# A change to a kernel

A Trainium2 kernel in raw Bass. Each change is traced through the code before it is run; then its result is given, and at the end why.

## The inputs

From the reference program:

~~~python
D_MODEL = 1024
BATCH = 1
SEQ = 512
DEPTH = 2
CHUNK = 64
N_MIXERS = 4
MIX_WIDTH = D_MODEL
GROUP_WIDTH = MIX_WIDTH // N_MIXERS
N_HEADS = 4
HEAD_DIM = GROUP_WIDTH // N_HEADS
CONV_WIDTH = 4
GDN_DK = HEAD_DIM
GDN_DV = HEAD_DIM
DIFF_DH = HEAD_DIM // 2
DIFF_DV = HEAD_DIM
Q_BLOCK = 128
REL_BUCKETS = 32
REL_MAX_DIST = 128
RG_C = 8.0
RG_BLOCKS = N_HEADS
RG_BLOCK_W = GROUP_WIDTH // RG_BLOCKS
GLA_DK = HEAD_DIM // 2
GLA_DV = HEAD_DIM
GLA_RANK = 16
GLA_TAU = 16.0
D_FF = 2816
N_EXPERTS = 8
TOP_K = 2
D_FF_EXPERT = 3584
MOE_BLOCK = 128
N_DENSE = (DEPTH + 1) // 2
N_MOE = DEPTH // 2
EPS = 1e-6
SPLIT_SIZES = (
    N_HEADS * GDN_DK, N_HEADS * GDN_DK, N_HEADS * GDN_DV, N_HEADS * GDN_DV, N_HEADS, N_HEADS,
    N_HEADS * 2 * DIFF_DH, N_HEADS * 2 * DIFF_DH, N_HEADS * DIFF_DV,
    GROUP_WIDTH, GROUP_WIDTH,
    N_HEADS * GLA_DK, N_HEADS * GLA_DK, N_HEADS * GLA_DV, N_HEADS * GLA_DV, GLA_RANK,
)
D_IN = sum(SPLIT_SIZES)
f32 = jnp.float32
~~~

The reference program's inputs, by name, type and shape:

~~~text
x: float32 [1, 512, 1024]
norm_mix: float32 [2, 1024]
w_in: float32 [2, 1024, 3096]
a_conv: float32 [2, 4, 768]
a_A_log: float32 [2, 4]
a_dt_bias: float32 [2, 4]
a_norm: float32 [2, 64]
b_lambda: float32 [2, 4, 32]
b_norm: float32 [2, 64]
rel_bias: float32 [32, 4]
c_conv_w: float32 [2, 4, 256]
c_conv_b: float32 [2, 256]
c_w_a: float32 [2, 4, 64, 64]
c_b_a: float32 [2, 256]
c_w_x: float32 [2, 4, 64, 64]
c_b_x: float32 [2, 256]
c_a_param: float32 [2, 256]
d_w_lr: float32 [2, 16, 128]
d_b_lr: float32 [2, 128]
d_norm: float32 [2, 64]
w_out: float32 [2, 1024, 1024]
norm_ffn: float32 [2, 1024]
ffn_w_gate: float32 [1, 1024, 2816]
ffn_w_up: float32 [1, 1024, 2816]
ffn_w_down: float32 [1, 2816, 1024]
moe_router: float32 [1, 1024, 8]
moe_w_gate: float32 [1, 8, 1024, 3584]
moe_w_up: float32 [1, 8, 1024, 3584]
moe_w_down: float32 [1, 8, 3584, 1024]
norm_final: float32 [1024]
~~~

## The kernel

This version passes the check below. Parts that the changes do not touch are left out, as marked.

~~~python
import math
from contextlib import ExitStack
import numpy as np
import concourse.bass as bass
# ... lines 5 to 10 stand in the diff
P = 128
T = 512
NT = T // P
D = 1024
KD = D // P
# ... lines 16 to 19 left out
NC = T // CH
EPS = 1e-6
NEG = -1e30
FF = 2816
FT = FF // P
# ... lines 25 to 28 left out
PASSES = -(-T // CAP)
SLOTS = [(0, 128), (128, CAP - 128)]
WIDTHS = [96, 112, 128, 144, 160, 176, 192, CAP]
NBANK = 8
# ... lines 33 to 41 left out
PARAMS = [("g_mix", 8), ("g_ffn", 8), ("a_conv", 24), ("c_conv", 8), ("c_cb", 2), ("c_ba", 2), ("c_bx", 2),
# ... lines 43 to 51 left out
CONV_A = ["k0", "k1", "q0", "q1", "v0", "v1"]
# ... lines 53 to 88 left out
PER_LAYER = {"conv_c": 2, "conv_a": 6, "silu_a": 6, "rg_loga": 2, "rg_a": 2, "rg_t": 2, "rg_r": 2, "rg_w": 2, "rg_q": 2,
# ... lines 90 to 93 left out
             "prob": 2 * H * NT, "attn": H * NT, "mix": KD}
# ... lines 95 to 112 left out
def build(nc, a, out, debug=None):
    ctx = ExitStack()
    debug = debug or {}
    stop = debug.get("stop", "end")
    def sb(name, shape, dt=F32):
        return ctx.enter_context(nc.sbuf_tensor(name, shape, dt))
    sems = {}
    def sem(name):
        if name not in sems:
            sems[name] = ctx.enter_context(nc.semaphore(name))
        return sems[name]
# ... lines 124 to 127 left out
    ps = [ctx.enter_context(nc.psum_tensor(f"ps{b}", [P, 512], F32)) for b in range(NBANK)]
    bank_full = [sem(f"bank_full{b}") for b in range(NBANK)]
    bank_free = [sem(f"bank_free{b}") for b in range(NBANK)]
    cst = sb("cst", [P, CW])
    par = sb("par", [P, L, PW])
    gate_w = sb("gate_w", [P, L, 4, P])
    wlr = sb("wlr", [P, L, P])
    router = sb("router", [P, KD, NE])
    bias = sb("bias", [P, H, T])
    lam_in = sb("lam_in", [P, L, 4, 32])
# ... lines 138 to 148 stand in the diff
    def pcol(l, name, j=0, lo=0, hi=P):
        o, _ = POFF[name]
        return par[lo:hi, l, o + j:o + j + 1]
    def m(off, n, width=512):
        v = M[:, off:off + n * width]
        return v.rearrange("p (n w) -> p n w", n=n) if n > 1 else v
# ... lines 155 to 165 left out
    PAD = m(15360, 8, 516)
    pads = {n: i for i, n in enumerate(["xc0", "xc1"] + CONV_A)}
    def pad(n):
        return PAD[:, pads[n], 3:515]
# ... lines 170 to 183 left out
    AT = HT[:, 0:4, :]
    AQ = HT[:, 4:8, :]
# ... lines 186 to 197 left out
    rn = m(6144, 1)
    aS = m(6656, 8, 256)
    BG = pad("xc0")
    gt1, gt2 = pad("xc1"), ggc[:, 0, :]
# ... lines 202 to 207 stand in the diff
    sgb = m(7168, 2)
    xet = m(8192, 8, 256)
    pm = m(10240, 4, 256)
    pt = m(11264, 2)
    yt = m(12288, 8, 256)
    ye = HT[:, 0:4, :].rearrange("p (s a) w -> p s (a w)", s=2)
    gfin = m(8192, 1, 1024)
    gu_w = RING[:, 0:2, :].rearrange("p a (b w) -> p (a b) w", w=2048)
    d_w = RING[:, 2, :].rearrange("p (a w) -> p a w", w=2048)
# ... lines 217 to 237 left out
    toep = nc.dram_tensor("toep", (H, P, 640), F32, kind="Internal").ap()
    spill = nc.dram_tensor("x_spill", (T, D), F32, kind="Internal").ap()
    bk = Banks()
    bk.take(("bias", 0), ("bias", 1))
    ffn_place, ffn_per = bk.loop([(g, w) for g in range(2)
                                  for w in ["g0", "u0", "g1", "u1"] + [f"y{i}" for i in range(8)]])
    ffn_base = None
    for l in range(L):
        bk.take(*[("nT", l, "m", d) for d in range(KD)])
# ... lines 247 to 286 left out
        bk.take(*[("nT", l, "f", d) for d in range(KD)])
        if l == 0:
            ffn_base = list(bk.count)
            ffn_trips = FT // 4
            bk.count = [c + ffn_trips * n for c, n in zip(bk.count, ffn_per)]
            bk.next = 0
            bk.take(*[("f", w) for w in ["g0", "u0", "g1", "u1"] + [f"y{i}" for i in range(8)]])
# ... lines 294 to 298 left out
    epi_place, epi_per = bk.loop([("yt", k) for k in range(4)] + [("o", k) for k in range(8)])
    GT = FTE // 4
    exp_per = [p + GT * g + e for p, g, e in zip(pro_per, grp_per, epi_per)]
# ... lines 302 to 307 stand in the diff
        if part == "pro":
            b, k = pro_place[key]
            return b, turn * exp_per[b] + (moe_base[b] + k)
        if part == "grp":
            b, k = grp_place[key]
            return b, turn * exp_per[b] + trip * grp_per[b] + (moe_base[b] + pro_per[b] + k)
        b, k = epi_place[key]
        return b, turn * exp_per[b] + (moe_base[b] + pro_per[b] + GT * grp_per[b] + k)
    def claim(pe, u):
        b, n = u
        if not isinstance(n, int) or n > 1:
            pe.wait_ge(bank_free[b], n - 1)
        return ps[b]
    def filled(eng, u):
        eng.wait_ge(bank_full[u[0]], u[1])
        return ps[u[0]]
    def evacuated(eng, u):
        eng.wait_ge(bank_free[u[0]], u[1])
# ... lines 326 to 329 left out
    gu_full = [sem(f"gu_full{j}") for j in range(4)]
    d_full = [sem(f"d_full{j}") for j in range(2)]
    GU0 = FT // 4
# ... lines 333 to 347 left out
    block = ctx.enter_context(nc.Block())
    @block.sync
    def _(sp):
# ... lines 351 to 353 left out
        sp.dma_start(M[0:32, 0:640], a["onehot"]).then_inc(sem("rel_in"), 16)
        sp.dma_start(M[0:32, 640:644], a["rel_bias"]).then_inc(sem("rel_in"), 16)
# ... lines 356 to 361 left out
        sp.dma_start(toep, M[0:4, None, 1024:1664].to_broadcast([H, P, 640])).then_inc(sem("toep_out"), 16)
        sp.wait_ge(sem("toep_out"), 16)
        for h in range(H):
            src = bass.AP(tensor=toep.tensor, offset=h * P * 640 + 127, ap=[[639, P], [1, T]])
            sp.dma_start(bias[:, h, :], src).then_inc(sem("bias_in"), 16)
        for l in range(L):
# ... lines 368 to 370 left out
            for n, slot in enumerate(w_slots):
                if l == 0 and n == 0:
                    continue
                if n < 3:
                    if l:
                        sp.wait_ge(bank_full[use(("f", "y7"))[0]], use(("f", "y7"))[1])
# ... lines 377 to 379 left out
                elif n < 7:
                    sp.wait_ge(bank_full[use(w_last(l)[n - 3])[0]], use(w_last(l)[n - 3])[1])
                else:
                    u = use(w_last(l)[n - 3])
                    sp.wait_ge(bank_full[u[0]], u[1])
# ... lines 385 to 393 left out
                sp.wait_ge(sem("spilled"), 16)
            sp.dma_start(X[:], x_dram if l == 0 else spill_v).then_inc(sem("x_back"), 16)
            if stop == f"mix{l}":
# ... lines 397 to 420 stand in the diff
                    break
        if stop == "end":
            sp.wait_ge(sem("counted"), 1)
            n_max = sp.value_load(n_int[0:1, 0:1], min_val=0, max_val=T)
            with sp.Fori(0, PASSES) as p:
                with sp.If(n_max > p * CAP):
                    with sp.Fori(0, NE) as e:
                        turn = p * NE + e
                        with sp.Fori(0, GT) as i:
                            for g in range(2):
                                for f in range(2):
                                    j = 2 * g + f
                                    sp.wait_ge(sem("sg_read"), (turn * GT + i) * 4 + (j + 3))
                                    sp.dma_start(gu_w[:, j, :], a["moe_gu"][e, 4 * i + j]).then_inc(gu_full[j], 16)
                                sp.wait_ge(sem("d_read"), (turn * GT + i) * 2 + (g + 1))
                                sp.dma_start(d_w[:, g, :].rearrange("p (f w) -> p f w", f=2),
                                             a["moe_d"][e, bass.ds(4 * i + 2 * g, 2)].rearrange("f p w -> p f w")).then_inc(d_full[g], 16)
# ... lines 438 to 446 left out
        for name, ap in dumps:
            sp.dma_start(a[name], ap({"MIX": MIX, "X": X, "HT": HT, "M": M, "small": small})).then_inc(sem("dumped"), 16)
# ... lines 449 to 451 left out
    def _(pe):
        mm = nc.tensor.matmul
        def done(ins, u):
            ins.then_inc(bank_full[u[0]], 1)
        def norm_t(l, w, src):
            pe.wait_ge(sem("xn"), NT * nth_norm(l, w) + NT)
            for d in range(KD):
                u = use(("nT", l, w, d))
                bank = claim(pe, u)
                for i in range(NT):
                    ins = nc.tensor.transpose(bank[:, i * P:(i + 1) * P], src[:, i, d * P:(d + 1) * P], ident)
                done(ins, u)
            for d in range(KD):
                evacuated(pe, use(("nT", l, w, d)))
        def setup():
            pe.wait_ge(sem("consts_in"), 16)
            pe.wait_ge(sem("rel_in"), 32)
            for k, (lo, n) in enumerate([(0, 320), (320, 320)]):
                u = use(("bias", k))
                done(mm(claim(pe, u)[0:4, 0:n], M[0:32, 640:644], M[0:32, lo:lo + n], start=True, stop=True), u)
# ... lines 472 to 725 left out
        def weigh(l, h):
# ... lines 727 to 731 left out
            for j in range(NT):
                ins = mm(bank[o:o + HD, j * P:T], vv[:, j, HD * h:HD * h + HD], aT[:, j, j * P:T],
                         start=(j == 0), stop=(j == NT - 1))
            done(ins, u)
        def scan_and_attend(l):
            for n in ("qb0", "qb1", "kb0", "kb1"):
                evacuated(pe, use(("pj", l, n)))
            for n in range(H * NT):
# ... lines 740 to 744 left out
                for c in range(2):
                    r = 64 * (h % 2) + 32 * c
                    u = use(("s", l, h, i, c))
                    done(mm(claim(pe, u)[:, 0:(i + 1) * P], qkb[r:r + 32, h // 2, i * P:(i + 1) * P],
# ... lines 749 to 759 left out
        def out_proj(l):
            pe.wait_ge(sem("mix"), of_layer(l, "mix", KD))
            pe.wait_ge(w_full[1], 16 * (3 * l + 3))
            pe.wait_ge(w_full[2], 16 * (3 * l + 3))
            for i in range(NT):
                for n in range(2):
                    u = use(("wo", l, i, n))
                    bank = claim(pe, u)
                    for k in range(KD):
                        w = RING[:, 1 + k // 4, :].rearrange("p (k c) -> p k c", k=4)
# ... lines 770 to 808 stand in the diff
            bank = claim(pe, u)
            for i in range(NT):
                for k in range(KD):
                    ins = mm(bank[:, 8 * i:8 * i + 8], HT[:, k, i * P:(i + 1) * P], router[:, k, :],
                             start=(k == 0), stop=(k == KD - 1))
# ... lines 814 to 817 left out
            for i in range(NT):
                for j in range(i + 1):
                    ins = mm(bank[:, 8 * i:8 * i + 8], C("ones") if j < i else C("before"), msk[:, j, :],
                             start=(j == 0), stop=(j == i))
            for j in range(NT):
                ins = mm(bank[:, 32:40], C("ones"), msk[:, j, :], start=(j == 0), stop=(j == NT - 1))
            done(ins, u)
        def expert(turn, width):
            pe.wait_ge(sem("onehot"), turn * 4 + 4)
            for k in range(4):
                u = moe_use(turn, ("x", k), "pro")
                bank = claim(pe, u)
                for q in range(2):
                    d = 2 * k + q
                    for i in range(NT):
                        ins = mm(bank[:, 256 * q:256 * q + width], XN[:, i, d * P:(d + 1) * P],
# ... lines 834 to 841 left out
            with pe.Fori(0, GT) as i:
# ... lines 843 to 845 left out
                for g in range(2):
                    for f in range(2):
                        j = 2 * g + f
                        pe.wait_ge(gu_full[j], load * 16 + (16 * gu_before[j] + 16))
                        w = gu_w[:, j, :].rearrange("p (s k c) -> p s k c", s=2, k=KD)
                        u = moe_use(turn, (g, f"gu{f}"), "grp", i)
                        bank = claim(pe, u)
                        for s in range(2):
                            for k in range(KD):
                                ins = mm(bank[:, 256 * s:256 * s + width], w[:, s, k, :], xet[:, k, 0:width],
                                         start=(k == 0), stop=(k == KD - 1))
                        done(ins, u)
                    pe.wait_ge(d_full[g], load * 16 + (16 * d_before[g] + 16))
# ... lines 859 to 894 left out
        def experts():
            pe.wait_ge(sem("counted"), 1)
            n_max = pe.value_load(n_int[0:1, 0:1], min_val=0, max_val=T)
            with pe.Fori(0, PASSES) as p:
                with pe.If(n_max > p * CAP):
                    with pe.Fori(0, NE) as e:
                        turn = p * NE + e
                        n_e = pe.value_load(n_int[0:1, bass.ds(e + 1, 1)], min_val=0, max_val=T)
# ... lines 903 to 930 left out
    def _(act):
        fn = nc.scalar.activation
        step = link(act, "act")
        def free(ins, u):
            ins.then_inc(bank_free[u[0]], 1)
        def inverse_root(dst, tmp, src, scale, signal):
            step(fn(tmp, src, ACT.Ln, scale=scale, bias=EPS))
            fn(dst, tmp, ACT.Exp, scale=-0.5).then_inc(signal, 1)
        def norm(l, w):
# ... lines 940 to 943 left out
            for i in range(NT):
                if w == "f":
                    for n in range(2):
                        evacuated(act, use(("wo", l, i, n)))
# ... lines 948 to 953 stand in the diff
                        scale=pcol(l, "g_mix" if w == "m" else "g_ffn", d)), u)
        def setup():
            act.wait_ge(sem("par_in"), 16)
            for l in range(L):
                o = POFF["c_ap"][0]
                step(fn(su[:, 2 * l:2 * l + 2], par[:, l, o:o + 2], ACT.Abs))
                step(fn(nA[32:36, l:l + 1], pcol(l, "a_al", 0, 32, 36), ACT.Exp))
            step(fn(su[:, 4:8], su[:, 0:4], ACT.Exp, scale=-1.0))
# ... lines 962 to 964 left out
        def tiles(l, *names):
            for n in names:
                u = use(("pj", l, n))
                if n in pads:
                    free(fn(pad(n), filled(act, u)[:], ACT.Copy), u)
                elif n[:2] == "gc":
                    free(fn(ggc[:, int(n[2]), :], filled(act, u)[:], ACT.Gelu_apprx_tanh), u)
                elif n[:2] == "rd":
                    free(fn(srd[:, int(n[2]), :], filled(act, u)[:], ACT.Silu), u)
                elif n[:2] == "ga":
                    free(fn(sga[:, int(n[2]), :], filled(act, u)[:], ACT.Silu), u)
        def silus(l):
            for k, n in enumerate(CONV_A):
                act.wait_ge(sem("conv_a"), of_layer(l, "conv_a", k + 1))
                fn(pad(n), MIX[:, [0, 1, 2, 3, 6, 7][k], :], ACT.Silu).then_inc(sem("silu_a"), 1)
        def rglru(l):
            for w, dst in (("a", rga), ("x", rgx)):
                for p in range(2):
                    u = use(("rg", l, p, w))
                    free(fn(dst[p], filled(act, u)[:], ACT.Sigmoid, bias=pcol(l, "c_b" + w, p)), u)
# ... lines 985 to 989 left out
            for p in range(2):
                fn(rla[p], rga[p], ACT.Exp, scale=-1.0).then_inc(sem("rg_a"), 1)
            for p in range(2):
# ... lines 993 to 995 left out
                fn(rga[p], rga[p], ACT.Exp, scale=-1.0).then_inc(sem("rg_r"), 1)
# ... lines 997 to 999 left out
        def square(l, who, src):
            for p in range(2):
                act.wait_ge(sem(f"raw_{who}"), of_layer(l, f"raw_{who}", p + 1))
                fn(squares[who][p], src[p], ACT.Square).then_inc(sem(f"sq_{who}"), 1)
# ... lines 1004 to 1007 left out
        def head_roots(l, who):
            for p in range(2):
                evacuated(act, use(("hs", l, who, p)))
                fn(squares[who][p], squares[who][p], ACT.Exp, scale=-0.5).then_inc(sem(f"root_{who}"), 1)
        def gla_decay(l):
# ... lines 1013 to 1024 left out
            fn(de1, dD1, ACT.Exp, scale=1.0 / 16).then_inc(sem("d_exp"), 1)
            fn(de2, dD1, ACT.Exp, scale=-1.0 / 16).then_inc(sem("d_exp"), 1)
            fn(deG, dG, ACT.Exp, scale=1.0 / 16).then_inc(sem("d_exp"), 1)
            act.wait_ge(sem("d_dec"), of_layer(l, "d_dec", 2))
            fn(de3, dD2, ACT.Exp, scale=1.0 / 16).then_inc(sem("d_exp"), 1)
# ... lines 1030 to 1035 left out
        def project(l):
# ... lines 1037 to 1055 left out
            for k in range(4):
                evacuated(act, use(("ss", l, k)))
                fn(KQ[:, k, :], KQ[:, k, :], ACT.Exp, scale=-0.5).then_inc(sem("root_kq"), 1)
            head_roots(l, "d")
        def gdn(l):
# ... lines 1061 to 1065 left out
            for w, dst in (("kbg", tok_kbg), ("kd", tok_kd), ("vb", tok_vb)):
                for p in range(2):
                    u = use(("tr", l, w, p))
                    free(fn(dst[:, :, p * P:(p + 1) * P], filled(act, u)[:].rearrange("p (t c) -> p t c", t=NT), ACT.Copy), u)
            for n in range(1, LEVELS):
                for t in range(NT):
# ... lines 1072 to 1077 left out
                    free(fn(Ps[t % 2], filled(act, u)[:], ACT.Copy), u)
        def gdn_scan(l):
            for p in range(2):
                u = use(("w", l, p))
                free(fn(wT[:, p, :], filled(act, u)[:], ACT.Copy), u)
            for k in range(2):
                u = use(("u", l, k))
                free(fn(uu[:, 2 * k:2 * k + 2, :], filled(act, u)[:].rearrange("p (t c) -> p t c", t=2), ACT.Copy), u)
        def scan_and_attend(l):
# ... lines 1087 to 1097 left out
            for p in range(2):
                u = use(("ai", l, p))
                free(fn(MIX[:, p, :], filled(act, u)[:], ACT.Copy), u)
            turn(l, H * NT - 1)
            square(l, "a", [MIX[:, 0, :], MIX[:, 1, :]])
            square(l, "b", [MIX[:, 2, :], MIX[:, 3, :]])
# ... lines 1104 to 1107 left out
        def turn(l, n):
            h, i = n // NT, n % NT
            if i == 0 and h:
                filled(act, use(("ob", l, h - 1)))
# ... lines 1112 to 1137 stand in the diff
        def experts():
            act.wait_ge(sem("counted"), 1)
            n_max = act.value_load(n_int[0:1, 0:1], min_val=0, max_val=T)
            with act.Fori(0, PASSES) as p:
                with act.If(n_max > p * CAP):
                    with act.Fori(0, NE) as e:
                        turn_ = p * NE + e
                        for k in range(4):
                            u = moe_use(turn_, ("x", k), "pro")
                            bank = filled(act, u)
                            for q in range(2):
                                ins = fn(xet[:, 2 * k + q, 0:CAP], bank[:, 256 * q:256 * q + CAP], ACT.Identity,
                                         scale=pcol(1, "g_ffn", 2 * k + q))
                            free(ins, u)
                        for s, (lo, n) in enumerate(SLOTS):
                            u = moe_use(turn_, ("pt", s), "pro")
                            free(fn(pt[0:n, s, :], filled(act, u)[0:n, :], ACT.Copy), u)
                        with act.Fori(0, GT) as i:
                            for g in range(2):
                                for f in range(2):
                                    u = moe_use(turn_, (g, f"gu{f}"), "grp", i)
                                    act.wait_ge(sem("sg_read"), (turn_ * GT + i) * 4 + (2 * g + f + 5))
                                    fn(sgb[:, f, 0:CAP], filled(act, u)[:, 0:CAP], ACT.Silu).then_inc(sem("esilu"), 1)
                        for k in range(4):
# ... lines 1162 to 1164 left out
                            free(fn(ye[0:n, s, half * 512:(half + 1) * 512], filled(act, u)[0:n, :], ACT.Copy), u)
# ... lines 1166 to 1172 left out
        for l in range(L):
# ... lines 1174 to 1178 left out
            if stop == f"mix{l}":
                act.sem_inc(sem("act_end"), 1)
                return
            norm(l, "f")
            if l == 0:
                ffn(l)
                if stop == "ffn0":
                    act.sem_inc(sem("act_end"), 1)
                    return
            else:
                route()
        experts()
    @block.gpsimd
    def _(pool):
        nc.gpsimd.memset(PAD[:, :, 0:3], 0.0).then_inc(sem("pads"), 1)
        pool.wait_ge(sem("bias_in"), 16 * H)
        nc.gpsimd.memset(bias[0:CH, :, T - CH:T], NEG).then_inc(sem("bias_ready"), 1)
        lv = C("levels").rearrange("p (n w) -> p n w", n=LEVELS)
        idb = ident[:, None, :].to_broadcast([P, H, P])
        for l in range(L):
            pool.wait_ge(sem("consts_in"), 16)
            for h in range(H):
                evacuated(pool, use(("kk", l, h)))
            for n in range(LEVELS):
                for t in range(NT):
                    k = n * NT + t
                    if k >= 2:
                        pn, pt_ = (n, t - 2) if t > 1 else (n - 1, t + 2)
# ... lines 1207 to 1212 left out
                    if n == 0:
                        pool.wait_ge(sem("mask_lt"), of_layer(l, "mask_lt", k + 1))
                        nc.gpsimd.tensor_tensor(TT[:, t, :].rearrange("p (h w) -> p h w", h=H), idb, lt,
                                                ALU.subtract).then_inc(sem("tt0"), 1)
# ... lines 1217 to 1219 left out
    def _(dve):
        v = nc.vector
        step = link(dve, "dve")
        def free(ins, u):
            ins.then_inc(bank_free[u[0]], 1)
        def norm(l, w, src, dst):
            if w == "m" and l:
                dve.wait_ge(sem("spilled"), 16)
# ... lines 1228 to 1233 stand in the diff
        def setup():
            dve.wait_ge(sem("consts_in"), 16)
            for k in range(2):
                u = use(("bias", k))
                ins = v.tensor_copy(M[0:4, 1024 + 320 * k:1024 + 320 * k + 320], filled(dve, u)[0:4, 0:320])
# ... lines 1239 to 1241 left out
            dve.sem_inc(sem("rel_rows"), 2)
# ... lines 1243 to 1254 left out
            for l in range(L):
# ... lines 1256 to 1259 left out
                step(v.tensor_tensor(su[:, 28:29], su[:, 21 + 2 * l:22 + 2 * l], su[:, 20 + 2 * l:21 + 2 * l], ALU.subtract))
# ... lines 1261 to 1263 left out
        def conv(l, src, weights, j, dst, b=None, ready=None):
            o = POFF[weights][0] + 4 * j
            w = [par[:, l, o + k:o + k + 1] for k in range(4)]
            s = PAD[:, src, :]
            step(v.tensor_scalar(dst, s[:, 0:512], w[0], b, ALU.mult, *( [ALU.add] if b is not None else [])))
            for k in range(1, 4):
                ins = v.scalar_tensor_tensor(dst, s[:, k:k + 512], w[k], dst, ALU.mult, ALU.add)
# ... lines 1271 to 1274 left out
        def first_tiles(l):
            u = use(("pj", l, "sm"))
            free(v.tensor_copy(sm[:, :], filled(dve, u)[:]), u)
            u = use(("pj", l, "qd"))
            free(v.tensor_scalar(qd, filled(dve, u)[:], 32.0 ** -0.5, None, ALU.mult), u)
            u = use(("pj", l, "kd"))
            free(v.tensor_copy(kd, filled(dve, u)[:]), u)
            if l == 0:
                dve.wait_ge(sem("pads"), 1)
            for p in range(2):
                evacuated(dve, use(("pj", l, f"xc{p}")))
                conv(l, p, "c_conv", p, xcv[p], pcol(l, "c_cb", p), sem("conv_c"))
        def values(l):
            for i in range(NT):
                u = use(("vv", l, i))
                free(v.tensor_copy(vv[:, i, :], filled(dve, u)[:]), u)
        def conv_a(l, *names):
            for n in names:
                k = CONV_A.index(n)
                evacuated(dve, use(("pj", l, n)))
                conv(l, pads[n], "a_conv", k, MIX[:, [0, 1, 2, 3, 6, 7][k], :], None, sem("conv_a"))
        def attention_tiles(l, *names):
            for n in names:
                k = ("qb0", "qb1", "kb0", "kb1").index(n)
                u = use(("pj", l, n))
                src = filled(dve, u)
                if k < 2:
                    free(v.tensor_scalar(qkb[:, k, :], src[:], 32.0 ** -0.5, None, ALU.mult), u)
                else:
                    free(v.tensor_copy(qkb[:, k, :], src[:]), u)
        def rglru(l):
# ... lines 1306 to 1313 left out
            for p in range(2):
# ... lines 1315 to 1319 left out
                v.tensor_tensor(MIX[:, 4 + p, :], rga[p], ggc[:, p, :], ALU.mult).then_inc(sem("mix"), 1)
        def head_norm(l, who, base, g, gatebuf, const=None):
            for p in range(2):
                dve.wait_ge(sem(f"root_{who}"), of_layer(l, f"root_{who}", p + 1))
                o = MIX[:, base + p, :]
                step(v.tensor_tensor(o, o, squares[who][p], ALU.mult))
                if gatebuf is None:
                    ins = v.tensor_scalar(o, o, pcol(l, g), const, ALU.mult, ALU.mult)
                else:
                    ins = v.scalar_tensor_tensor(o, o, pcol(l, g), gatebuf[:, p, :], ALU.mult, ALU.mult)
# ... lines 1330 to 1337 left out
        def gla_decay(l):
# ... lines 1339 to 1342 left out
            v.tensor_scalar(gt1[r, :], sm[r, :], pcol(l, "a_dt", 0, 32, 36), None, ALU.add).then_inc(sem("a_zb"), 1)
# ... lines 1344 to 1346 left out
            v.tensor_tensor(chunks(dD1), chunks(dG), at_token(dG, CH // 2), ALU.subtract).then_inc(sem("d_dec"), 1)
            v.tensor_tensor(chunks(dD2), at_token(dG, CH - 1), chunks(dG), ALU.subtract).then_inc(sem("d_dec"), 1)
# ... lines 1349 to 1386 left out
        def gla_out(l):
            for p in range(2):
# ... lines 1389 to 1393 left out
                dve.sem_inc(sem("raw_d"), 1)
# ... lines 1395 to 1427 left out
        def gdn(l):
            for p in range(2):
# ... lines 1430 to 1432 left out
                v.tensor_tensor(chunks(e3[p]), at_token(gp[p], CH - 1), chunks(gp[p]), ALU.subtract).then_inc(sem("a_d2"), 1)
# ... lines 1434 to 1495 left out
        def scan_end(l):
            for p in range(2):
# ... lines 1498 to 1502 left out
                dve.sem_inc(sem("raw_a"), 1)
        def scan_and_attend(l):
            dve.wait_ge(sem("bias_ready"), 1)
            filled(dve, use(("u", l, 1)))
            for n in range(H * NT):
# ... lines 1508 to 1514 left out
                for c in range(2):
                    u = use(("s", l, h, i, c))
                    free(v.tensor_tensor_reduce(out=sc[:, 2 * s + c, 0:w], in0=filled(dve, u)[:, 0:w],
                                                in1=bias[:, h, T - w:T], scale=1.0, scalar=-3e38, op0=ALU.add,
# ... lines 1519 to 1531 left out
        def gather(l, h):
            u = use(("ob", l, h))
            r = slice(HD * (h % 2), HD * (h % 2) + HD)
            free(v.tensor_copy(MIX[r, 2 + h // 2, :], filled(dve, u)[r, :]), u)
            if h % 2:
                evacuated(dve, u)
                evacuated(dve, use(("ob", l, h - 1)))
                dve.sem_inc(sem("raw_b"), 1)
# ... lines 1540 to 1551 left out
        def residual(l):
            dve.wait_ge(sem("x_back"), 16 * (l + 1))
            for i in range(NT):
                for n in range(2):
                    u = use(("wo", l, i, n))
                    xs = X[:, i, n * 512:(n + 1) * 512]
                    free(v.tensor_tensor(xs, xs, filled(dve, u)[:], ALU.add), u)
# ... lines 1559 to 1588 stand in the diff
        def route():
            u = use(("lg",))
            idx = C("idx").rearrange("p (t e) -> p t e", t=4)
            free(v.tensor_copy(lg, filled(dve, u)[:, 0:32].rearrange("p (t e) -> p t e", t=4)), u)
            evacuated(dve, u)
            def best(src, top, first, onehot):
                step(v.tensor_reduce(top, src, AX.X, ALU.max))
                b = top[:, :, None].to_broadcast([P, 4, 8])
                step(v.tensor_tensor(mtmp, src, b, ALU.not_equal))
# ... lines 1598 to 1603 left out
            step(v.tensor_tensor(e1, m2, m1, ALU.subtract))
            dve.sem_inc(sem("gap"), 1)
# ... lines 1606 to 1622 left out
        def experts():
            dve.wait_ge(sem("counted"), 1)
            n_max = dve.value_load(n_int[0:1, 0:1], min_val=0, max_val=T)
            dve.sem_inc(sem("sg_read"), 6)
            dve.sem_inc(sem("d_read"), 2)
            dve.sem_inc(sem("passed"), 1)
            v.memset(yt[:, :, 0:CAP], 0.0).then_inc(sem("yt_zero"), 1)
            with dve.Fori(0, PASSES) as p:
                with dve.If(n_max > p * CAP):
                    with dve.Fori(0, NE) as e:
# ... lines 1633 to 1640 left out
                        with dve.Fori(0, GT) as i:
                            load = turn * GT + i
                            for g in range(2):
                                for f in range(2):
# ... lines 1645 to 1650 left out
                                    dve.sem_inc(sem("sg_read"), 1)
                                    dve.sem_inc(bank_free[u[0]], 1)
# ... lines 1653 to 1660 left out
                                dve.sem_inc(sem("d_read"), 1)
# ... lines 1662 to 1670 left out
            dve.sem_inc(sem("moe_done"), 1)
# ... lines 1672 to 1677 left out
        for l in range(L):
# ... lines 1679 to 1683 left out
            if stop == f"mix{l}":
                dve.wait_ge(sem("x_back"), 16 * (l + 1))
                dve.sem_inc(sem("dve_end"), 1)
# ... lines 1687 to 1689 left out
            if l == 0:
                ffn(l)
                if stop == "ffn0":
                    dve.sem_inc(sem("dve_end"), 1)
# ... lines 1694 to 1775 left out
~~~

## The check

Each version is built for the chip and then run in the instruction-level simulator with its race detector on. The run must end, and the outputs must be finite and agree with the reference within bounds. A version can fail by a data race, a semaphore race, a deadlock, NaN or inf, wrong values, a read of memory that it has not written, or a refusal by the build. The simulator fills memory that was never written with NaN and refuses most reads of bytes that still belong to an earlier tile. The race detector takes semaphore waits and drains, with what follows from them, as order. Queue order serves between TensorE's matmuls and transposes, except in the row-tile case below; on another engine it does not order a compute instruction's write after an earlier compute instruction's read, whatever the distance. It also counts as data races, when nothing orders them, two engines on one PSUM bank and 32-partition quadrant, reads included; two matmuls from different row tiles of one tiling mode into one bank and quadrant; and two Pool instructions in which different Q7 cores both read or both write the same 16 partitions, the cores being counted from each operand's start partition. A wait on an engine's compute instruction covers its earlier compute instructions. Most reads of SBUF or PSUM bytes last written under another tensor's name are refused, padding included.

## Change 1, to the kernel above

~~~diff
--- before.py
+++ after.py
@@ -5,6 +5,7 @@
 from concourse import mybir
 from concourse.alu_op_type import AluOpType as ALU
 F32 = mybir.dt.float32
+F32R = mybir.dt.float32r
 I32 = mybir.dt.int32
 ACT = mybir.ActivationFunctionType
 AX = mybir.AxisListType
@@ -138,11 +139,18 @@
     small = sb("small", [P, 480])
     n_int = sb("n_int", [P, 1 + NE], I32)
     X = sb("X", [P, NT, D])
-    HT = sb("HT", [P, KD, T])
-    MIX = sb("MIX", [P, KD, T])
     RING = sb("RING", [P, 3, 4096])
     kb_w = sb("kb_w", [P, KD * P])[:]
-    M = sb("M", [P, 19488])
+    with ExitStack() as mixers:
+        HT = mixers.enter_context(nc.sbuf_tensor("HT", [P, KD, T], F32))
+        MIX = mixers.enter_context(nc.sbuf_tensor("MIX", [P, KD, T], F32))
+        M = mixers.enter_context(nc.sbuf_tensor("M", [P, 19488], F32))
+    HTH = sb("HTH", [P, KD, T], F32R)
+    HTL = sb("HTL", [P, KD, T], F32R)
+    ACTR = sb("ACTR", [P, 2, 4, T], F32R)
+    sb("plain", [P, 2048])
+    GUR = sb("GUR", [P, 2, 2, 2048], F32R)
+    DR = sb("DR", [P, 2, 2048], F32R)
     def C(name):
         o, w = COFF[name]
         return cst[:, o:o + w]
@@ -202,6 +210,8 @@
     at = m(0, 2)
     sc = m(2048, 4)
     aT = m(4096, 4)
+    sgf = m(4096, 2)
+    actf = m(5120, 2)
     XN = m(0, 4, 1024)
     junk = m(4096, 1, 1024)
     actb = m(5120, 4)
@@ -302,6 +312,13 @@
     def use(key):
         return bk.uses[key]
     def ffn_use(trip, key):
+        if key[0] == "last":
+            j = key[1] - 1
+            b, k = ffn_place[(j // 2 % 2, f"u{j % 2}")]
+            return b, trip * ffn_per[b] + (ffn_base[b] + k - (ffn_per[b] if j < 0 else 0))
+        if key[0] == "lastd":
+            b, k = ffn_place[(1 - key[1], "y7")]
+            return b, trip * ffn_per[b] + (ffn_base[b] + k - (ffn_per[b] if key[1] == 0 else 0))
         b, k = ffn_place[key]
         return b, trip * ffn_per[b] + (ffn_base[b] + k)
     def moe_use(turn, key, part, trip=None):
@@ -397,24 +414,25 @@
                 break
             filled(sp, use(("wo", l, NT - 1, 1)))
             if l == 0:
-                with sp.Fori(0, FT // 4) as i:
+                for j in range(4):
+                    sp.dma_start(gu_w[:, j, :], a["ffn_gu"][j]).then_inc(gu_full[j], 16)
+                    if j % 2:
+                        g = j // 2
+                        sp.dma_start(d_w[:, g, :].rearrange("p (f w) -> p f w", f=2),
+                                     a["ffn_d"][2 * g:2 * g + 2].rearrange("f p w -> p f w")).then_inc(d_full[g], 16)
+                with sp.Fori(1, FT // 4) as i:
                     for g in range(2):
                         for f in range(2):
                             j = 2 * g + f
-                            b, k = ffn_place[(g, f"u{f}")]
-                            sp.wait_ge(bank_full[b], i * ffn_per[b] + (ffn_base[b] + k - ffn_per[b]))
+                            sp.wait_ge(sem("gu_split"), i * 4 + (j - 3))
                             sp.dma_start(gu_w[:, j, :], a["ffn_gu"][4 * i + j]).then_inc(gu_full[j], 16)
-                        b, k = ffn_place[(g, "y7")]
-                        sp.wait_ge(bank_full[b], i * ffn_per[b] + (ffn_base[b] + k - ffn_per[b]))
+                        sp.wait_ge(sem("d_split"), i * 2 + (g - 1))
                         sp.dma_start(d_w[:, g, :].rearrange("p (f w) -> p f w", f=2),
                                      a["ffn_d"][bass.ds(4 * i + 2 * g, 2)].rearrange("f p w -> p f w")).then_inc(d_full[g], 16)
-                last = FT // 4 - 1
                 for f in range(2):
-                    u = ffn_use(last, (0, f"u{f}"))
-                    sp.wait_ge(bank_full[u[0]], u[1])
+                    sp.wait_ge(sem("gu_split"), FT - 5 + f)
                     sp.dma_start(gu_w[:, f, :], a["ffn_gu"][FT - 2 + f]).then_inc(gu_full[f], 16)
-                u = ffn_use(last, (0, "y7"))
-                sp.wait_ge(bank_full[u[0]], u[1])
+                sp.wait_ge(sem("d_split"), FT // 2 - 2)
                 sp.dma_start(d_w[:, 0, :].rearrange("p (f w) -> p f w", f=2),
                              a["ffn_d"][FT - 2:FT].rearrange("f p w -> p f w")).then_inc(d_full[0], 16)
                 if stop == "ffn0":
@@ -770,39 +788,45 @@
                         ins = mm(bank[:], MIX[:, k, i * P:(i + 1) * P], w[:, k % 4, n * 512:(n + 1) * 512],
                                  start=(k == 0), stop=(k == KD - 1))
                     done(ins, u)
-        def ffn_tile(j, f, ug, uu_):
-            w = gu_w[:, j, :].rearrange("p (s k c) -> p s k c", s=2, k=KD)
+        def split_products(bank, stat, mov, start, stop):
+            mm(bank, stat[0], mov[0], start=start, stop=False)
+            mm(bank, stat[0], mov[1], start=False, stop=False)
+            return mm(bank, stat[1], mov[0], start=False, stop=stop)
+        def ffn_tile(f, ug, uu_):
+            w = GUR[:, f].rearrange("p v (s k c) -> p v s k c", s=2, k=KD)
             for s, u in ((0, ug), (1, uu_)):
                 bank = claim(pe, u)
                 for k in range(KD):
-                    ins = mm(bank[:], w[:, s, k, :], HT[:, k, :], start=(k == 0), stop=(k == KD - 1))
+                    ins = split_products(bank[:], [w[:, 0, s, k, :], w[:, 1, s, k, :]], [HTH[:, k, :], HTL[:, k, :]],
+                                         start=(k == 0), stop=(k == KD - 1))
                 done(ins, u)
         def ffn_down(g, us, n_act):
-            w = d_w[:, g, :].rearrange("p (f c) -> p f c", f=2)
+            w = DR[:].rearrange("p v (f c) -> p v f c", f=2)
             for q in range(0, 8, 4):
                 for f in range(2):
                     if q == 0:
-                        pe.wait_ge(sem("act_ready"), n_act + f)
+                        pe.wait_ge(sem("act_split"), n_act + f)
                     for y in range(q, q + 4):
                         bank = claim(pe, us[y]) if f == 0 else ps[us[y][0]]
                         i, n = y // 2, y % 2
-                        ins = mm(bank[:], actb[:, 2 * g + f, i * P:(i + 1) * P], w[:, f, n * 512:(n + 1) * 512],
-                                 start=(f == 0), stop=(f == 1))
+                        ins = split_products(bank[:], [ACTR[:, v, 2 * g + f, i * P:(i + 1) * P] for v in range(2)],
+                                             [w[:, v, f, n * 512:(n + 1) * 512] for v in range(2)],
+                                             start=(f == 0), stop=(f == 1))
                         if f:
                             done(ins, us[y])
         def ffn(l):
             with pe.Fori(0, FT // 4) as i:
                 for g in range(2):
                     for f in range(2):
-                        pe.wait_ge(gu_full[2 * g + f], i * 16 + 16)
-                        ffn_tile(2 * g + f, f, ffn_use(i, (g, f"g{f}")), ffn_use(i, (g, f"u{f}")))
-                    pe.wait_ge(d_full[g], i * 16 + 16)
+                        pe.wait_ge(sem("gu_split"), i * 4 + (2 * g + f + 1))
+                        ffn_tile(f, ffn_use(i, (g, f"g{f}")), ffn_use(i, (g, f"u{f}")))
+                    pe.wait_ge(sem("d_split"), i * 2 + (g + 1))
                     ffn_down(g, [ffn_use(i, (g, f"y{y}")) for y in range(8)], i * 4 + (2 * g + 1))
             n = FT // 4
             for f in range(2):
-                pe.wait_ge(gu_full[f], 16 * (n + 1))
-                ffn_tile(f, f, use(("f", f"g{f}")), use(("f", f"u{f}")))
-            pe.wait_ge(d_full[0], 16 * (n + 1))
+                pe.wait_ge(sem("gu_split"), 4 * n + f + 1)
+                ffn_tile(f, use(("f", f"g{f}")), use(("f", f"u{f}")))
+            pe.wait_ge(sem("d_split"), 2 * n + 1)
             ffn_down(0, [use(("f", f"y{y}")) for y in range(8)], 4 * n + 1)
         def route():
             u = use(("lg",))
@@ -948,6 +972,11 @@
                 fn(junk, X[:, i, :], ACT.Square, accum_out=ssq[:, i:i + 1]).then_inc(sem("ssq"), 1)
                 act.wait_ge(sem("ssq"), NT * nth_norm(l, w) + i + 1)
             inverse_root(rst, vtmp, ssq, 1.0 / D, sem("rstd"))
+            if w == "f" and l == 0:
+                for d in range(KD):
+                    fn(HTH[:, d, :], filled(act, use(("nT", l, w, d)))[:], ACT.Identity,
+                       scale=pcol(l, "g_ffn", d)).then_inc(sem("ht_high"), 1)
+                return
             for d in range(0, KD, 2):
                 u = use(("nT", l, w, d))
                 free(fn(HT[:, d, :], filled(act, u)[:], ACT.Identity,
@@ -1112,26 +1141,37 @@
             u = use(("at", l, h, i))
             w = (i + 1) * P
             free(fn(aT[:, 0:i + 1, i * P:(i + 1) * P], filled(act, u)[:, 0:w].rearrange("p (j c) -> p j c", j=i + 1), ACT.Copy), u)
-        def ffn_act(ug, k, n, f):
-            if k is not None:
-                act.wait_ge(sem("act_ready"), k)
-            ins = fn(sgb[:, f, :], filled(act, ug)[:], ACT.Silu)
-            free(ins, ug)
+        def gu_high(k, free_use):
+            i, j = k
+            act.wait_ge(gu_full[j % 4], (i + j // 4) * 16 + 16)
+            act.wait_ge(bank_full[free_use[0]], free_use[1])
+            fn(GUR[:, j % 2, 0, :], gu_w[:, j % 4, :], ACT.Copy).then_inc(sem("gu_high"), 1)
+        def d_high(full, g, free_use):
+            act.wait_ge(d_full[g], full)
+            act.wait_ge(bank_full[free_use[0]], free_use[1])
+            fn(DR[:, 0, :], d_w[:, g, :], ACT.Copy).then_inc(sem("d_high"), 1)
         def ffn(l):
+            last = use(("nT", 0, "f", KD - 1))
+            gu_high((0, 0), last)
             with act.Fori(0, FT // 4) as i:
                 for g in range(2):
                     for f in range(2):
                         k = 2 * g + f
-                        if k >= 2:
-                            act.wait_ge(sem("act_ready"), i * 4 + (k - 1))
-                        else:
-                            act.wait_ge(sem("sg_free"), i * 2 + (k + 1))
+                        gu_high((i, k + 1), ffn_use(i, ("last", k)))
+                        act.wait_ge(sem("sg_free"), i * 4 + (k + 1))
                         ug = ffn_use(i, (g, f"g{f}"))
-                        free(fn(sgb[:, f, :], filled(act, ug)[:], ACT.Silu), ug)
+                        free(fn(sgf[:, f, :], filled(act, ug)[:], ACT.Silu), ug)
+                        if f == 0:
+                            d_high(i * 16 + 16, g, ffn_use(i, ("lastd", g)))
+            n = FT // 4
             for f in range(2):
-                act.wait_ge(sem("act_ready"), 4 * (FT // 4) - 1 + f)
+                if f == 0:
+                    gu_high((n, 1), ffn_use(n - 1, (1, "u1")))
+                act.wait_ge(sem("sg_free"), 4 * n + f + 1)
                 u = use(("f", f"g{f}"))
-                free(fn(sgb[:, f, :], filled(act, u)[:], ACT.Silu), u)
+                free(fn(sgf[:, f, :], filled(act, u)[:], ACT.Silu), u)
+                if f == 0:
+                    d_high(16 * (n + 1), 0, ffn_use(n - 1, (1, "y7")))
         def route():
             act.wait_ge(sem("gap"), 1)
             fn(w2, e1, ACT.Exp).then_inc(sem("gap_exp"), 1)
@@ -1228,6 +1268,13 @@
             for i in range(NT):
                 dve.wait_ge(sem("rstd"), nth_norm(l, w) + 1)
                 v.tensor_scalar(dst[:, i, :], src[:, i, :], rst[:, i:i + 1], None, ALU.mult).then_inc(sem("xn"), 1)
+            if w == "f" and l == 0:
+                for d in range(KD):
+                    u = use(("nT", l, w, d))
+                    dve.wait_ge(sem("ht_high"), d + 1)
+                    free(v.scalar_tensor_tensor(HTL[:, d, :], filled(dve, u)[:], pcol(l, "g_ffn", d),
+                                                HTH[:, d, :].bitcast(F32), ALU.mult, ALU.subtract), u)
+                return
             for d in range(1, KD, 2):
                 u = use(("nT", l, w, d))
                 free(v.tensor_scalar(HT[:, d, :], filled(dve, u)[:], pcol(l, "g_mix" if w == "m" else "g_ffn", d), None, ALU.mult), u)
@@ -1559,30 +1606,52 @@
             for i in range(NT):
                 for n in range(2):
                     evacuated(dve, use(("wo", l, i, n)))
-        def ffn_pair(g, gus, ys, k):
-            for f in range(2):
-                ug, uu_ = gus[f]
-                dve.wait_ge(bank_free[ug[0]], ug[1])
-                bank = filled(dve, uu_)
-                v.tensor_tensor(actb[:, 2 * g + f, :], bank[:], sgb[:, f, :], ALU.mult).then_inc(sem("act_ready"), 1)
-                dve.wait_ge(sem("act_ready"), k + (f + 1))
-                dve.sem_inc(bank_free[uu_[0]], 1)
+        def ffn_low(dst, high, src):
+            return v.tensor_tensor(dst, src, high.bitcast(F32), ALU.subtract)
+        def gu_low(k):
+            i, j = k
+            dve.wait_ge(sem("gu_high"), i * 4 + (j + 1))
+            ffn_low(GUR[:, j % 2, 1, :], GUR[:, j % 2, 0, :], gu_w[:, j % 4, :]).then_inc(sem("gu_split"), 1)
+        def activate(i, g, f, ug, uu_):
+            k = 2 * g + f
+            evacuated(dve, ug)
+            v.tensor_tensor(actf[:, f, :], filled(dve, uu_)[:], sgf[:, f, :], ALU.mult).then_inc(sem("act_plain"), 1)
+            dve.wait_ge(sem("act_plain"), i * 4 + (k + 1))
+            dve.sem_inc(sem("sg_free"), 1)
+            dve.sem_inc(bank_free[uu_[0]], 1)
+            v.tensor_copy(ACTR[:, 0, k, :], actf[:, f, :]).then_inc(sem("act_high"), 1)
+            dve.wait_ge(sem("act_high"), i * 4 + (k + 1))
+            ffn_low(ACTR[:, 1, k, :], ACTR[:, 0, k, :], actf[:, f, :]).then_inc(sem("act_split"), 1)
+        def add_pair(ys):
             for y in range(8):
                 i, n = y // 2, y % 2
                 xs = X[:, i, n * 512:(n + 1) * 512]
                 free(v.tensor_tensor(xs, xs, filled(dve, ys[y])[:], ALU.add), ys[y])
+        def d_low(n, g):
+            dve.wait_ge(sem("d_high"), n)
+            ffn_low(DR[:, 1, :], DR[:, 0, :], d_w[:, g, :]).then_inc(sem("d_split"), 1)
         def ffn(l):
             dve.sem_inc(sem("sg_free"), 2)
+            gu_low((0, 0))
             with dve.Fori(0, FT // 4) as i:
                 for g in range(2):
-                    ffn_pair(g, [(ffn_use(i, (g, f"g{f}")), ffn_use(i, (g, f"u{f}"))) for f in range(2)],
-                             [ffn_use(i, (g, f"y{y}")) for y in range(8)], i * 4 + 2 * g)
-                    if g == 1:
-                        dve.sem_inc(sem("sg_free"), 2)
+                    for f in range(2):
+                        k = 2 * g + f
+                        gu_low((i, k + 1))
+                        activate(i, g, f, ffn_use(i, (g, f"g{f}")), ffn_use(i, (g, f"u{f}")))
+                        if f == 0:
+                            d_low(i * 2 + (g + 1), g)
+                    add_pair([ffn_use(i, (g, f"y{y}")) for y in range(8)])
                     for y in range(8):
                         evacuated(dve, ffn_use(i, (g, f"y{y}")))
-            ffn_pair(0, [(use(("f", f"g{f}")), use(("f", f"u{f}"))) for f in range(2)],
-                     [use(("f", f"y{y}")) for y in range(8)], 4 * (FT // 4))
+            n = FT // 4
+            for f in range(2):
+                if f == 0:
+                    gu_low((n, 1))
+                activate(n, 0, f, use(("f", f"g{f}")), use(("f", f"u{f}")))
+                if f == 0:
+                    d_low(2 * n + 1, 0)
+            add_pair([use(("f", f"y{y}")) for y in range(8)])
             for y in range(8):
                 evacuated(dve, use(("f", f"y{y}")))
             dve.sem_inc(sem("moved"), 1)
~~~

### Trace

1. The diff, hunk by hunk.
 - dtype: adds `F32R`.
 - allocation: `HT`, `MIX`, `M` move into the `mixers` stack, which closes. `HTH`, `HTL`, `ACTR`, "plain", `GUR`, `DR` are allocated after it.
 - views: `sgf = m(4096, 2)`, `actf = m(5120, 2)`.
 - `ffn_use`: keys "last", "lastd".
 - sync: first loads unrolled, later ones wait on `gu_split`, `d_split`.
 - tensor: three products per tile from `GUR`, `DR`, `ACTR`, `HTH`, `HTL`.
 - scalar: `HTH` in the layer 0 ffn norm; `gu_high`, `d_high`, Silu into `sgf`.
 - vector: `HTL`, `gu_low`, `activate`, `d_low`, `add_pair`.

2. Layout in bytes per partition. The old three are `HT` 8·512·4 = 16384, `MIX` 16384, `M` 19488·4 = 77952, 110720 in all. The new six are 16384, 16384, `ACTR` 2·4·512·4 = 16384, plain 8192, `GUR` 32768, `DR` 16384, 106496 in all. They reuse the released range, so space does not grow. In float offsets of `M`: `ACTR` 0..4096, plain 4096..6144, `GUR` 6144..14336, `DR` 14336..18432. The unnamed "plain" hole coincides exactly with `sgf` and `actf`, which confirms that the overlay is meant this way.

3. Norm, layer 0. ACT writes `HTH[:, d, :]` after `filled(... ("nT", l, w, d))` and increments `ht_high`; DVE waits for `d + 1`, reads the same bank, then frees it once. So the two engines do not meet on the bank. `HTH` lies on `HT`, `HTL` on `MIX`; the last PE reader of `MIX` is `out_proj`, whose `wo` banks precede the transposes. PE waits `evacuated` for every `d`, which covers both halves. Closed.

4. Is the operand form legal? The split tensors are written with F32R as output dtype, and PE reads them as F32R on both sides; DVE reads the high part through `bitcast(F32)`. The output of 512 fp32 columns is one bank. Only one input of each vector instruction is in PSUM. The first product carries `start`, the later ones accumulate. Nothing illegal appears in the printed lines.

5. Weight split, first trip. `gu_high((0, 0), last)` waits `gu_full[0] >= 16` and writes `GUR[:, 0, 0]`; `gu_low` waits `gu_high >= 1` and makes `gu_split` 1. For k=0, tile 1 goes to slot 1; key ("last", 0) gives j=-1, hence (1,"u1") of the trip before, harmless at trip 0 since slot 1 has no earlier reader. For k=1, tile 2 reuses slot 0 after (0,"u0"). For k=3, tile 4 reuses slot 0 after (1,"u0"), with `gu_full[0] >= i*16+32`.

6. Can the ring deadlock? The load of trip 1, j=0 waits `gu_split >= 4-3 = 1`, met by tile 0. A middle trip, i=3, j=2, waits 11, which is tile 10 split: right. Last: FT=22, five trips, tail f=0 waits 17 (tile 16), f=1 waits 18. At i=4, k=3 ACT needs `gu_full[0] >= 96`: five loads plus the tail load are six. `gu_low((5,1))` wants `gu_high >= 22`, and 22 are made. PE's last wait is 4·5+1+1 = 22. Closed.

7. Down weights. `d_high` for g=0 waits (1,"y7") of the previous trip, for g=1 (0,"y7") of this one, so the single `DR` is not overwritten under PE. ACT issues it after Silu f=0; PE reaches `d_split` after both tiles; tile 1 needs `gu_high` for tile 1, issued before. No cycle. The tail `d_full[0] >= 96` and `d_split >= 11` match the loads and `d_low(11, 0)`.

8. Activations. `sg_free` starts at 2, ACT waits k+1; at k=2 it waits 3, after the first `activate` has waited `act_plain`. `actf[:, 0]` is rewritten at k=2: its earlier reader, `ffn_low` at k=0, is followed by `add_pair` and waits on its `bank_free` increments, and a wait covers earlier instructions of that engine. `ACTR` is rewritten a trip later, after those y banks were filled by PE. Closed.

9. Do later readers of `M` still find what they need? `PAD = m(15360, 8, 516)`, so it runs from 15360 to 19488. `DR` runs from 14336 to 18432. Slot starts are 15360, 15876, 16392, 16908, 17424, 17940, then 18456. The first three columns of slots 0..5 therefore lie inside `DR`; slots 6 and 7 do not.

10. Who writes those columns? `nc.gpsimd.memset(PAD[:, :, 0:3], 0.0)` stands before the Pool engine's `for l in range(L)`, so it runs once. `first_tiles` confirms this with `if l == 0: dve.wait_ge(sem("pads"), 1)`. The projections write only `pad(n)`, which is `PAD[:, pads[n], 3:515]`. No changed line zeroes the margins again; the left-out lines are unchanged and cannot be read, but the printed single wait fits a single memset.

11. Was this safe before? The old dense ffn used `actb` at 5120..7168 and `sgb` at 7168..8192, with the weights in `RING`. It stayed below 15360, so the zeros lived through to layer 1. Now `fn(DR[:, 0, :], d_w[:, g, :], ACT.Copy)` writes 14336..16384 and `d_low` writes 16384..18432, in all eleven down groups of layer 0.

12. First meeting in layer 1. `first_tiles(1)` runs `conv(l, 0, "c_conv", ...)`, whose first instruction reads `s[:, 0:512]` of `PAD[:, 0, :]`. Columns 3 and up were rewritten under `M`; columns 0..2, at 15360..15362, were last written under `DR`, as weight highs. The check refuses most reads of bytes last written under another tensor's name, padding included. On hardware the convolution's first three tokens would take weights in place of zeros. The refusal comes before any output comparison.

13. Weighing. The dense ffn's semaphores, slots and bank hand-overs closed in steps 3 to 8. The clobbered pad margins are certain on every schedule, and the stale read occurs at the first convolution of layer 1. The forecast is a read of another tensor's bytes, with wrong values as the second choice if such a read went through.

Verdict before the run: it reads memory that it has not written, or goes out of bounds (chance of passing: 4 in 100).

### Result

The version read memory that it had not written, or went out of bounds.

~~~text
RuntimeError: Attempt to read data for sbuf tensor M (id: 20) accessed memory that's potentially conflicting with
  - DR (line 119, 
~~~

## Trying a fix

Steps 9 to 12 found this fault. The message names the read tensor M and the conflicting tensor DR, then is cut at line 119, a number that belongs to DR. DR holds M floats 14336..18432 and the margins of slots 0..5. A repair must zero them under M's name after the last use of DR.

~~~diff
--- before.py
+++ after.py
@@ -1655,4 +1655,6 @@
             for y in range(8):
                 evacuated(dve, use(("f", f"y{y}")))
+            v.memset(PAD[:, :, 0:3], 0.0).then_inc(sem("pads"), 1)
+            dve.wait_ge(sem("pads"), 2)
             dve.sem_inc(sem("moved"), 1)
         def route():
~~~

The vector engine reaches the memset after the last "y7" bank is filled, so the matmuls and both writers of DR are done. The count goes from 1 to 2, after the layer 0 wait for 1, and the wait for 2 orders the zeros before every layer 1 convolution. No space is added. The remaining risk is another part of M, above 8192, that a left-out line writes only once, or a race or rounding error that the refused read hid. Chance of passing: 73 in 100.

The patched version passed the check.

The run confirms that zeroing the margins after the layer 0 ffn removes the refused read and that no second fault shows in the simulator; the patched version was not run on a chip. It cures the fault and keeps the overlay. The wait for 2 stands before the `moved` increment, so that signal comes after the memset. The words "must zero them" in the try are too strong: a `DR` placed off the margins would also keep the zeros.

## Why change 1 failed

The deciding rule is the check's own: most reads of bytes last written under another tensor's name are refused, padding included. Before the change, layer 0's dense ffn wrote `M` only at 5120..8192, through `actb` and `sgb`, below the first margin at 15360, so one memset served both layers. The reader is likely the first `conv` in `first_tiles`; the message does not name it. By the code a chip would be harmed too: in layer 1 the convolutions of slots 0 to 5 would take split weights in place of zeros at their first three tokens (not run).

The trace in hindsight. Steps 2, 9, 10 and 12 hold and decide it: the overlay offsets, the six margins inside `DR`, the single memset and the first read in layer 1. Recounted, the sums 110720 and 106496, the 22 `gu_split` increments, the 96 on `gu_full[0]` and the eleven down groups hold. The result confirms that `DR` and `M` share bytes and that a stale read is refused. Step 10 relied on left-out lines; the patched version, which adds only a second memset and its wait, bears it out. It keeps the change's overlays, waits and bank hand-overs, so its pass supports steps 3 to 8 for the simulator.

To carry over. When new buffers are laid over an old scratch region between layers, list every part of that region initialised once and read again later, such as convolution padding, and check whether the new writes cover it.
